# A change to a kernel

A Trainium2 kernel in Tile. Each change is traced through the code before it is run; then its result is given, and at the end why.

## The inputs

From the reference program:

~~~python
D_MODEL = 2048
BATCH = 1
SEQ = 256
DEPTH = 1
MLA_HEADS = 8
QK_NOPE = 128
QK_ROPE = 64
V_HEAD = 128
Q_LORA = 512
KV_LORA = 512
ROPE_THETA = 10000.0
Q_BLOCK = 128
GDN_HEADS = 8
GDN_DK = 128
GDN_DV = 128
CONV_WIDTH = 4
CHUNK = 64
GDN_QK = GDN_HEADS * GDN_DK
GDN_V = GDN_HEADS * GDN_DV
CONV_CH = 2 * GDN_QK + GDN_V
D_FF = ((8 * D_MODEL // 3 + 255) // 256) * 256
EPS = 1e-6
IN_SIZES = (Q_LORA, KV_LORA, QK_ROPE, GDN_QK, GDN_QK, GDN_V, GDN_V, GDN_HEADS, GDN_HEADS, 2 * D_MODEL)
IN_WIDTH = Q_LORA + KV_LORA + QK_ROPE + 2 * GDN_QK + 2 * GDN_V + 2 * GDN_HEADS + 2 * D_MODEL
GRID_W = 64
MIX_WIDTH = D_MODEL
CONV_WIDTH_2 = MIX_WIDTH // 2
NA_HEADS = 16
NA_HEAD_DIM = (MIX_WIDTH - CONV_WIDTH_2) // NA_HEADS
NA_WIDTH = NA_HEADS * NA_HEAD_DIM
CONV_KERNEL = 31
WIN_ROWS_MAX = 8
WIN_COLS = 16
D_FF_2 = 4 * D_MODEL
IN_COLS = 2 * CONV_WIDTH_2 + 3 * NA_WIDTH
RMS_EPS = 1e-6
LN_EPS = 1e-5
NEG_INF = -1e30
_drawn_inputs = setup_inputs
def setup_inputs(seed=0):
    out = dict(first_inputs(seed))
    for name, value in second_inputs(seed + 1).items():
        if name != "x":
            out[name + "_2"] = value
    return out
def setup_inputs(seed=0):
    import zlib
    import numpy as np
    out = dict(_drawn_inputs(seed))
    spreads = {}
    factors = {'b_ada': 4.874,
     'norm_mix': 8.0,
     'norm_ffn': 8.0,
     'q_a_norm': 8.0,
     'kv_a_norm': 8.0,
     'gdn_norm': 8.0,
     'b_dw_2': 4.215,
     'conv_ln_b_2': 7.949,
     'rpb_2': 8.0}
    for name, (base, spread) in spreads.items():
        noise = np.random.default_rng([zlib.crc32(name.encode()), seed]).standard_normal(out[name].shape)
        drawn = base * np.exp(spread * noise) if base else spread * noise
        out[name] = jnp.asarray(drawn.astype(out[name].dtype))
    for name, factor in factors.items():
        out[name] = (out[name] * factor).astype(out[name].dtype)
    return out
~~~

## The kernel

This version passes the check below. Parts that the changes do not touch are left out, as marked.

~~~python
from contextlib import ExitStack
import numpy as np
import concourse.bass as bass
import concourse.tile as tile
from concourse import mybir
F32 = mybir.dt.float32
F32R = mybir.dt.float32r
I32 = mybir.dt.int32
AF = mybir.ActivationFunctionType
ALU = mybir.AluOpType
AX = mybir.AxisListType
P = 128
T = 256
D = 2048
KT = D // P
NH = 8
UNIT = 1024
NS = 2
KGROUPS = ((0,), (1,), (2, 3), (4, 5), (6, 7), (8, 9), (10, 11), (12, 13), (14, 15))
NC = 12
HGROUPS = (range(0, 16), range(16, 32), range(32, 44))
EPS = 1e-6
NEG = -1e30
_VEC = {}
_off = 0
for _n, _w in (("c", 16), ("norm_mix", 16), ("norm_ffn", 16), ("b_ada", 96), ("final_norm", 16),
               ("pre_mix", 16), ("post_mix", 16), ("pre_mlp", 16), ("post_mlp", 16), ("q_a", 4),
               ("kv_a", 4), ("conv_w", 96), ("gdn_norm", 1), ("w_dw", 248), ("b_dw", 8),
               ("ln_g", 8), ("ln_b", 8), ("invf", 1), ("dt", 8), ("alog", 8), ("sel", 1)):
    _VEC[_n] = (_off, _w)
    _off += _w
NVEC = _off
RATE0 = 1.3
NGO = (16, 16, 16, 24)
RATES = (0.7, 0.7, 0.62, 1.8, 0.75, 3.5, 4.2, 2.3)
AHEAD = 2
CONSTS = ("ident", "tri", "rot", "causal")
MASKS = ("id", "lv0t", "lv0", "lv1", "lv2", "lv3", "lv4", "lv5")
def _const_array():
    i = np.arange(P)
    s, c = i[:, None], i[None, :]
    out = {"ident": s == c, "tri": s <= c}
    rot = np.zeros((P, P), np.float32)
    for b in range(0, P, 64):
        for r in range(32):
            rot[b + 32 + r, b + r] = -1.0
            rot[b + r, b + 32 + r] = 1.0
    out["rot"] = rot
    out["causal"] = np.where(c <= s, 0.0, NEG)
    for lv in range(6):
        b = 1 << lv
        out[f"lv{lv}"] = ((s // (2 * b)) == (c // (2 * b))) & ((s // b) % 2 == 0) & ((c // b) % 2 == 1)
    out["lv0t"], out["id"] = out["lv0"].T, out["ident"]
    half = lambda m: np.concatenate([m[:64, :64], m[64:, 64:]], axis=0)
    return np.concatenate([np.asarray(out[n], np.float32) for n in CONSTS]
                          + [np.asarray(half(out[n]), np.float32) for n in MASKS], axis=1)
def _blocks(w, order, width=P, UNIT=UNIT):
    k, n = w.shape
    t = w.reshape(k // P, P, n // width, width)
    ks = np.array([o[0] for o in order])
    cs = np.array([o[1] for o in order])
    per = UNIT // width
    assert len(order) % per == 0
    t = t[ks, :, cs, :].reshape(len(order) // per, per, P, width)
    return np.ascontiguousarray(t.transpose(0, 2, 1, 3)).reshape(len(order) // per, P, UNIT)
def _cols(v):
    return np.ascontiguousarray(v.reshape(-1, P).T)
def layout(I):
    I = {k: np.asarray(v) for k, v in I.items()}
    A = {}
    A["x"] = np.ascontiguousarray(I["x"][0].T.reshape(KT // 2, 2, P, T).transpose(0, 2, 1, 3)).reshape(KT // 2, P, 2 * T)
    A["pos"] = np.ascontiguousarray(np.broadcast_to(I["positions"][0][None, :], (P, T)))
    invf = (np.float32(1.0) / np.power(np.float32(10000.0), np.arange(0, 64, 2, dtype=np.float32) / np.float32(64.0)))
    sel = np.zeros((P, 1), np.float32)
    sel[::32] = 1.0
    vec = {
        "c": _cols(I["c"][0]), "norm_mix": _cols(I["norm_mix"][0]), "norm_ffn": _cols(I["norm_ffn"][0]),
        "b_ada": _cols(I["b_ada"][0]), "final_norm": _cols(I["final_norm"]),
        "pre_mix": _cols(I["pre_mix_g_2"][0]), "post_mix": _cols(I["post_mix_g_2"][0]),
        "pre_mlp": _cols(I["pre_mlp_g_2"][0]), "post_mlp": _cols(I["post_mlp_g_2"][0]),
        "q_a": _cols(I["q_a_norm"][0]), "kv_a": _cols(I["kv_a_norm"][0]),
        "conv_w": I["conv_w"][0].reshape(4, 24, P).transpose(2, 1, 0).reshape(P, 96),
        "gdn_norm": I["gdn_norm"][0].reshape(P, 1),
        "w_dw": I["w_dw_2"][0].reshape(31, 8, P).transpose(2, 1, 0).reshape(P, 248),
        "b_dw": _cols(I["b_dw_2"][0]), "ln_g": _cols(I["conv_ln_g_2"][0]), "ln_b": _cols(I["conv_ln_b_2"][0]),
        "invf": np.tile(invf, 4)[:, None], "dt": np.broadcast_to(I["dt_bias"][0], (P, 8)),
        "alog": np.broadcast_to(I["A_log"][0], (P, 8)), "sel": sel,
    }
    A["vec"] = np.ascontiguousarray(np.concatenate([vec[n] for n in _VEC], axis=1), dtype=np.float32)
    A["const"] = _const_array()
    wa = I["w_ada"][0]
    scsh = lambda o, n: [wa[:, D + o:D + o + n], wa[:, o:o + n]]
    A["adas"] = _blocks(np.concatenate(sum([scsh(P * q, P) for q in range(NS)], []), 1), [(k, q) for q in range(NS) for k in range(KT)], 256)
    pairs = sum([scsh(256 * q, 256) for q in range(NS // 2, 8)], [])
    A["ada0"] = _blocks(np.concatenate(pairs, 1), [(k, q) for q in range(8 - NS // 2) for k in range(KT)], 512, 512)
    A["adaf"] = _blocks(wa[:, 3 * D:4 * D], [(k, q) for q in range(4) for k in range(KT)], 512)
    A["ada1"] = _blocks(np.concatenate([wa[:, 2 * D:3 * D], wa[:, 4 * D:]], 1), [(k, q) for q in range(12) for k in range(KT)], 512)
    wi = I["w_in"][0]
    first = np.concatenate([wi[:, :1024], wi[:, 4160:5184], wi[:, 5200:]], 1)
    A["wk"] = _blocks(first, [(k, c) for g in KGROUPS for c in range(NC) for k in g], 512)
    parts = [wi[:, 1024:1088], wi[:, 5184:5200], np.zeros((D, 48), np.float32)]
    for h in range(NH):
        for b in (1088, 2112, 3136):
            parts.append(wi[:, b + 128 * h:b + 128 * h + 128])
    A["wq"] = _blocks(np.concatenate(parts, 1), [(k, c) for c in range(25) for k in range(KT)])
    uq = I["w_uq"][0].reshape(512, 8, 192)
    parts = []
    for h in range(0, 8, 2):
        parts += [uq[:, h, 128:], uq[:, h + 1, 128:], uq[:, h, :128], uq[:, h + 1, :128]]
    A["wuq"] = _blocks(np.concatenate(parts, 1), [(k, c) for c in range(12) for k in range(4)])
    ukv = I["w_ukv"][0].reshape(512, 8, 2, 128)
    A["wuk"] = _blocks(ukv[:, :, 0].reshape(512, 1024), [(k, c) for c in range(8) for k in range(4)])
    A["wuv"] = _blocks(ukv[:, :, 1].reshape(512, 1024), [(k, c) for c in range(2) for k in range(4)], 512)
    A["woab"] = _blocks(np.concatenate([I["w_o_mla"][0], I["w_o_gdn"][0]], 0),
                        [(k + 8 * u, c) for u in range(2) for c in range(4) for k in range(8)], 512)
    A["wo"] = _blocks(I["w_o"][0], [(k, c) for k in range(16) for c in range(4)] + [(k, c) for c in range(4, 16) for k in range(16)])
    wgu = I["w_gate_up"][0]
# ... lines 118 to 132 left out
    dc = np.clip(w[None] - w[:, None], -15, 15) + 15
    bias = np.where(inside, I["rpb_2"][0][:, dr, dc], np.float32(NEG)).astype(np.float32)
    A["bias"] = np.ascontiguousarray(bias.reshape(16, 2, P, T).transpose(0, 2, 1, 3)).reshape(16, P, 2 * T)
    return A
def emit(nc, tc, st, a):
    V, S, G, PE = nc.vector, nc.scalar, nc.gpsimd, nc.tensor
    sb = st.enter_context(tc.tile_pool(name="sb", bufs=1))
    pp = st.enter_context(tc.tile_pool(name="pp", bufs=1, space=bass.MemoryType.PSUM))
    dr = st.enter_context(tc.tile_pool(name="dr", bufs=1, space=bass.MemoryType.DRAM))
    NB = {"raw": 6, "hi": 3, "lo": 3, "H": 16, "G": 16, "Y": 16, "Z": 2, "zt": 4, "up": 2, "th": 2, "s2": 6, "qk": 2,
          "yi": 2, "kk": 2, "k1": 7, "ca": 2, "tx": 4, "vb": 1, "og": 1, "sa": 2, "ada": 1}
    AS = {"acc": "k1", "rb": "k1", "wT": "k1", "S": "k1", "qe": "k1"}
    cnt = [0]
    def tl(tag, shape=(P, T), dt=F32, bufs=None):
        cnt[0] += 1
        slot = AS.get(tag, tag)
        return sb.tile(list(shape), dt, tag=slot, name=f"{tag}{cnt[0]}", bufs=bufs or NB[slot])
    spare = {}
    def half(tag):
        if tag in spare:
            return spare.pop(tag)
        t = tl(tag, (P, 2 * T))
        spare[tag] = t[:, T:]
        return t[:, :T]
    def sm(n, dt=F32):
        return tl("sm", (P, n), dt, bufs=24)
    PB = {"ps": 4, "ax": 3, "O": 1}
    def ps(tag, n=T):
        cnt[0] += 1
        return pp.tile([P, n], F32, tag=tag, name=f"{tag}{cnt[0]}", bufs=PB[tag])
    def one(name, shape, dt=F32):
        return sb.tile(list(shape), dt, tag=name, name=name, bufs=1)
    vec = one("vec", (P, NVEC))
    S.dma_start(vec, a["vec"])
    const = one("const", (P, P * len(CONSTS) + 64 * len(MASKS)))
    cn = {n: const[:, P * i:P * i + P] for i, n in enumerate(CONSTS)}
    for i, n in enumerate(MASKS):
        cn[n] = const[:, P * len(CONSTS) + 64 * i:P * len(CONSTS) + 64 * i + 64]
    ident = cn["ident"]
    def vc(name, i=0, n=1):
        return vec[:, _VEC[name][0] + i:_VEC[name][0] + i + n]
    ones = one("ones", (P, P))
    G.memset(ones, 1.0)
    filler, credit, rate = [], [0.0], [0.0]
    def pump():
        credit[0] += rate[0]
        while credit[0] >= 1.0:
            credit[0] -= 1.0
            if not step():
                credit[0] = 0.0
    def step():
        while filler:
            try:
                next(filler[0])
                return True
            except StopIteration:
                filler.pop(0)
        return False
    def drain():
        while step():
            pass
    def merge(*gens):
        live = [[0.0, i, gen] for i, gen in enumerate(gens)]
        while live:
            e = min(live, key=lambda e: e[:2])
            try:
                e[0] += next(e[2])
            except StopIteration:
                live.remove(e)
    class Stream:
        def __init__(self, name, width=P, tag="raw"):
            self.src, self.w, self.i, self.u, self.ready, self.tag = a[name], width, UNIT, 0, [], tag
            self.size = a[name].shape[-1]
        def unit(self):
            raw = tl(self.tag, (P, self.size))
            nc.sync.dma_start(raw, self.src[self.u])
            self.u += 1
            return raw
        def ahead(self, n=1):
            for _ in range(n):
                raw = self.unit()
                hi, lo = tl("hi", (P, UNIT), F32R), tl("lo", (P, UNIT), F32R)
                nh = 1
                for i in range(nh):
                    sl = slice(UNIT * i // nh, UNIT * (i + 1) // nh)
                    S.activation(hi[:, sl], raw[:, sl], AF.Copy)
                    V.tensor_tensor(lo[:, sl], raw[:, sl], hi[:, sl].bitcast(F32), op=ALU.subtract)
                self.ready.append((hi, lo))
        def next(self):
            if self.i == UNIT:
                if not self.ready:
                    self.ahead()
                self.hi, self.lo = self.ready.pop(0)
                self.i = 0
                pump()
            sl = slice(self.i, self.i + self.w)
            self.i += self.w
            return self.hi[:, sl], self.lo[:, sl]
    HI, LO = slice(0, T), slice(T, 2 * T)
    def mm(out, stream, x, first, last):
        wh, wl = stream.next()
        PE.matmul(out, wh, x[:, HI], start=first, stop=False)
        PE.matmul(out, wh, x[:, LO], start=False, stop=False)
        PE.matmul(out, wl, x[:, HI], start=False, stop=last)
    turn = {}
    def mm2(out, stream, x, first, last):
        wh, wl = stream.next()
        name = id(out.tensor)
        turn[name] = wide = first or not turn[name]
        if wide:
            PE.matmul(out, wh, x, start=first, stop=False)
        PE.matmul(out[:, LO], wl, x[:, HI], start=False, stop=last and wide)
        if not wide:
            PE.matmul(out, wh, x, start=False, stop=last)
    def proj(out, stream, xs, mm=mm):
        for i, x in enumerate(xs):
            mm(out, stream, x, i == 0, i == len(xs) - 1)
    def proj_g(out, stream, xs, mm=mm):
        for i, x in enumerate(xs):
            mm(out, stream, x, i == 0, i == len(xs) - 1)
            yield 0.35
    def proj_tok_g(outs, stream, xs):
        n = len(xs)
        for i, x in enumerate(xs):
            wh, wl = stream.next()
            for j, out in enumerate(outs):
                h = slice(P * j, P * j + P)
                l = slice(T + P * j, T + P * j + P)
                PE.matmul(out, x[:, h], wh, start=(i == 0), stop=False)
                PE.matmul(out, x[:, h], wl, start=False, stop=False)
                PE.matmul(out, x[:, l], wh, start=False, stop=(i == n - 1))
            yield 1.36
    def proj_tok(outs, stream, xs):
        for _ in proj_tok_g(outs, stream, xs):
            pass
    def split(tag, src, scale=None):
        t = tl(tag, (P, 2 * T), F32R)
        if scale is None:
            S.activation(t[:, HI], src, AF.Copy)
            V.tensor_tensor(t[:, LO], src, t[:, HI].bitcast(F32), op=ALU.subtract)
        else:
            S.activation(t[:, HI], src, AF.Copy, scale=scale)
            V.scalar_tensor_tensor(t[:, LO], src, scale, t[:, HI].bitcast(F32), op0=ALU.mult, op1=ALU.subtract)
        return t
    def newton(src, n, mul, eps):
        v = sm(n)
        if isinstance(eps, float):
            V.tensor_scalar(v, src, mul, eps, op0=ALU.mult, op1=ALU.add)
        else:
            V.scalar_tensor_tensor(v, src, mul, eps, op0=ALU.mult, op1=ALU.add)
        return rsqrt(v, n)
# ... lines 284 to 286 left out
        V.tensor_scalar(i1, v.bitcast(I32), 1, None, op0=ALU.logical_shift_right)
        V.tensor_scalar(y.bitcast(I32), i1, -1, 0x5F1FFFF9, op0=ALU.mult, op1=ALU.add)
        c = 0.703952253
        V.tensor_tensor(t, y, y, op=ALU.mult)
        V.scalar_tensor_tensor(t, t, -c, v, op0=ALU.mult, op1=ALU.mult)
        V.scalar_tensor_tensor(y, t, c * 2.38924456, y, op0=ALU.add, op1=ALU.mult)
        V.tensor_tensor(t, y, y, op=ALU.mult)
        V.tensor_tensor(t, t, v, op=ALU.mult)
        V.tensor_scalar(w, t, 0.375, -1.25, op0=ALU.mult, op1=ALU.add)
        V.tensor_tensor(w, w, t, op=ALU.mult)
        V.scalar_tensor_tensor(y, w, 1.875, y, op0=ALU.add, op1=ALU.mult)
        return y
    class SumSq:
        def __init__(self):
            self.terms = []
        def add(self, src, scale=1.0):
            if len(self.terms) == 2:
                G.tensor_tensor(self.terms[0], self.terms[0], self.terms[1], op=ALU.add)
                self.terms.pop()
            q = tl("th" if self.terms else "acc")
            S.activation(q, src, AF.Square, scale=scale)
            self.terms.append(q)
    def tok_sums(sums):
        p = ps("ax")
        for i, s in enumerate(sums):
            terms = s.terms if isinstance(s, SumSq) else s
            for j in range(2):
                for n, t in enumerate(terms):
                    PE.matmul(p[:, 2 * i + j:2 * i + j + 1], t[:, P * j:P * j + P], ones[:, 0:1],
                              start=(n == 0), stop=(n == len(terms) - 1))
        return p[:, :2 * len(sums)]
    def bcast(out, r):
        for j in range(2):
            PE.transpose(out[:, P * j:P * j + P], r[:, j:j + 1].to_broadcast([P, P]), ident)
    def bcast_ps(r):
        p = ps("ax")
        bcast(p, r)
        return p
    def bcast_sb(r):
        p = ps("ax")
        bcast(p, r)
        t = tl("rb")
        S.activation(t, p, AF.Copy)
        return t
    mv = one("mv", (P, 96))
    cact = one("cact", (P, 16))
    def ada_pe(stream, chunks):
        n = P * len(chunks)
        p = ps("O", n)
        for k in range(0, KT, 4):
# ... lines 337 to 342 left out
            for g in range(4):
                o = n * g % stream.size
                PE.matmul(p[32 * g:32 * g + 32, :], cact[:, k + g:k + g + 1].to_broadcast([P, 32]),
                          w[n * g // stream.size][:, o:o + n], start=(k == 0), stop=(k == KT - 4), tile_position=(0, 32 * g))
        s = tl("ada", (P, n))
        S.activation(s, p, AF.Copy)
        ada_fin(s, chunks, vc("sel"))
        yield
    def ada_dve(stream, chunks):
# ... lines 352 to 363 left out
        yield
        ada_fin(s, chunks, ones[:, 0:1])
        yield
    def ada_fin(s, chunks, rhs):
        q = ps("ax")
        for i in range(len(chunks)):
            PE.matmul(q[:, i:i + 1], s[:, P * i:P * i + P], rhs, start=True, stop=True)
        n = len(chunks) // 2
        for i in (0, n):
            c = chunks[i]
            V.tensor_tensor(mv[:, c:c + n], q[:, i:i + n], vc("b_ada", c, n), op=ALU.add)
    tc_ = sm(16)
    S.activation(tc_, vc("c", 0, 16), AF.Tanh, scale=0.5)
    V.scalar_tensor_tensor(tc_, tc_, 1.0, vc("c", 0, 16), op0=ALU.add, op1=ALU.mult)
    V.tensor_scalar(cact, tc_, 0.5, None, op0=ALU.mult)
    x = []
    acc = None
    for k in range(KT // 2):
# ... lines 382 to 388 left out
        else:
            V.tensor_tensor(acc, acc, s, op=ALU.add)
    S.dma_start(ident, a["const"][:, :P])
    def modulate(src, rb, norm, sc, sh):
        g = sm(1)
        V.scalar_tensor_tensor(g, mv[:, sc:sc + 1], 1.0, norm, op0=ALU.add, op1=ALU.mult)
        t = tl("ca")
        V.scalar_tensor_tensor(t, src, g, rb, op0=ALU.mult, op1=ALU.mult)
        h = tl("H", (P, 2 * T), F32R)
        S.activation(h[:, HI], t, AF.Identity, bias=mv[:, sh:sh + 1])
        V.scalar_tensor_tensor(h[:, LO], t, mv[:, sh:sh + 1], h[:, HI].bitcast(F32), op0=ALU.add, op1=ALU.subtract)
        return h
    adas, ada0, wk = Stream("adas"), Stream("ada0", tag="Y"), Stream("wk", 512)
    h = []
    def ada_group(ks):
        if ks[0] < NS:
            for k in ks:
                yield from ada_pe(adas, [16 + k, k])
        else:
            for k in ks[::2]:
                yield from ada_pe(ada0, [16 + k, 17 + k, k, k + 1])
        for k in ks:
            h.append(modulate(x[k], rb, vc("norm_mix", k), 16 + k, k))
    start = ada_group(KGROUPS[0])
    rb = bcast_sb(newton(tok_sums([[acc[:, :T], acc[:, T:]]]), 2, 1.0 / D, EPS))
    filler.append(start)
    ltok = [[tl(n, (P, 512)) for n in c] for c in (("kk", "kk"), ("vb", "Z"))]
    ztok = [[tl("zt", (P, 512)) for _ in range(2)] for _ in range(2)]
    gtok = [[tl("G", (P, 512)) for _ in range(2)] for _ in range(8)]
    gkept = [[dr.tile([P, 512], F32, tag=f"g{c}{j}", name=f"gkept{c}{j}", bufs=1) for j in range(2)] for c in range(8)]
    accs = ltok + ztok + gtok
    lsq = sm(4)
    for gi, ks in enumerate(KGROUPS):
        drain()
        if gi + 1 < len(KGROUPS):
            nx = KGROUPS[gi + 1]
            filler.append(ada_group(nx))
            rate[0] = (4 * len(nx) if nx[0] < NS else 2 * len(nx)) / (6 * len(ks)) * RATE0
        for c in range(NC):
            if gi == 0 and c == 4:
                S.dma_start(const[:, P:], a["const"][:, P:])
            outs = [ps("ps", 512) for _ in range(2)]
            proj_tok(outs, wk, [h[k] for k in ks])
            for j in range(2):
                d = accs[c][j]
                if gi == 0:
                    S.activation(d, outs[j], AF.Copy)
                else:
                    V.tensor_tensor(d, outs[j], d, op=ALU.add)
                if gi < len(KGROUPS) - 1:
                    continue
                if c < 2:
                    t = tl("og", (P, 512))
                    S.activation(t, d, AF.Square, accum_out=lsq[:, 2 * c + j:2 * c + j + 1])
                elif c < 4:
                    t = tl("og", (P, 512))
                    S.activation(t, d, AF.Tanh, scale=0.5)
                    V.scalar_tensor_tensor(d, t, 1.0, d, op0=ALU.add, op1=ALU.mult)
                else:
                    S.activation(d, d, AF.Tanh, scale=0.5)
                    S.dma_start(gkept[c - 4][j], d)
    drain()
    ada1, adaf = Stream("ada1"), Stream("adaf")
    for q in range(4):
        filler.append(ada_dve(ada1, [32 + 4 * q + i for i in range(4)]))
    for q in range(4):
        filler.append(ada_dve(adaf, [48 + 4 * q + i for i in range(4)]))
    for q in range(4):
        filler.append(ada_dve(ada1, [64 + 4 * q + i for i in range(4)]))
    rate[0] = RATES[0]
    wq = Stream("wq")
    pm = ps("ps")
    proj(pm, wq, h)
    mz = tl("Z", (P, 512))
    misc = mz[:, :T]
    S.activation(misc, pm, AF.Copy)
    pt = ps("ax")
    for j in range(2):
        PE.transpose(pt[:, P * j:P * j + P], misc[:, P * j:P * j + P], ident)
    lg = one("lg", (P, 2, 16))
    V.tensor_copy(lg, pt.rearrange("p (j c) -> p j c", j=2)[:, :, 64:80])
    beta, g, ab, nb, ex, u, ln = [one(n, (P, 2, 8)) for n in ("beta", "g", "ab", "nb", "ex", "u", "ln")]
    S.activation(beta, lg[:, :, 0:8], AF.Tanh, scale=0.5)
    V.tensor_scalar(beta, beta, 0.5, 0.5, op0=ALU.mult, op1=ALU.add)
    V.tensor_tensor(g, lg[:, :, 8:16], vc("dt", 0, 8)[:, None, :].to_broadcast([P, 2, 8]), op=ALU.add)
    V.tensor_scalar(nb, g, -1.0, None, op0=ALU.mult)
    V.tensor_tensor(ab, g, nb, op=ALU.max)
    S.activation(ex, ab, AF.Exp, scale=-1.0)
    V.tensor_scalar(u, ex, 1.0, None, op0=ALU.add)
    S.activation(ln, u, AF.Ln)
    V.scalar_tensor_tensor(nb, u, -1.0, ex, op0=ALU.add, op1=ALU.subtract)
    V.reciprocal(ab, u)
    V.tensor_tensor(nb, nb, ab, op=ALU.mult)
    V.tensor_tensor(ln, ln, nb, op=ALU.subtract)
    V.scalar_tensor_tensor(g, g, 0.0, ln, op0=ALU.max, op1=ALU.add)
    ea = sm(8)
    S.activation(ea, vc("alog", 0, 8), AF.Exp)
    V.tensor_scalar(ea, ea, -1.0, None, op0=ALU.mult)
    V.tensor_tensor(g, g, ea[:, None, :].to_broadcast([P, 2, 8]), op=ALU.mult)
    pg = ps("ax")
    PE.matmul(pg[:, 0:16], cn["tri"], g.rearrange("p j c -> p (j c)"), start=True, stop=True)
    PE.matmul(pg[:, 16:32], ones, g.rearrange("p j c -> p (j c)"), start=True, stop=True)
    cum, kdf, bef = [one(n, (P, 2, 8)) for n in ("cum", "kdf", "bef")]
    f16 = lambda t: t.rearrange("p j c -> p (j c)")
    V.tensor_copy(f16(cum), pg[:, 0:16])
    V.tensor_tensor(f16(kdf), pg[:, 16:32], f16(cum), op=ALU.subtract)
    S.activation(kdf, kdf, AF.Exp)
    S.activation(bef, cum, AF.Exp)
    V.tensor_tensor(bef, bef, beta, op=ALU.mult)
    hb, ncum = one("hb", (P, 2, 8)), one("ncum", (P, 2, 8))
    V.tensor_scalar(ncum, cum, -1.0, None, op0=ALU.mult)
    V.tensor_scalar(hb, beta, 0.5, None, op0=ALU.mult)
    yb = []
    HALF = (slice(0, P), slice(P, T))
    R2 = (slice(0, 64), slice(64, P))
    AJ = [(i, j) for i in range(2) for j in range(2)]
    gn = one("gn", (P, 1))
    V.tensor_scalar(gn, vc("gdn_norm"), 0.5, None, op0=ALU.mult)
    def by_head(t, hp):
        return t[:, :, 2 * hp:2 * hp + 2].rearrange("p j a -> p a j")
    def conv4(c, out):
        p = ps("ps", 2 * T)
        yield from proj_g(p, wq, h, mm2)
        t = tl("th")
        S.activation(t, p[:, LO], AF.Copy)
        up = tl("up", (P, T + 32))
        G.memset(up[:, 0:3], 0.0)
        V.tensor_tensor(up[:, 3:3 + T], p[:, HI], t, op=ALU.add)
        y = tl("s2")
        S.activation(y, up[:, 3:3 + T], AF.Copy, scale=vc("conv_w", 4 * c + 3))
        for i in range(3):
            V.scalar_tensor_tensor(y, up[:, i:i + T], vc("conv_w", 4 * c + i), y, op0=ALU.mult, op1=ALU.add)
        t = tl("th")
        S.activation(t, y, AF.Tanh, scale=0.5)
        v3 = lambda q: q.rearrange("p (j c) -> p j c", j=2)
        V.scalar_tensor_tensor(out, v3(t), 1.0, v3(y), op0=ALU.add, op1=ALU.mult)
    W = one("wide", (P, 2, 2, P))
    G.memset(W, 0.0)
    W4 = W.rearrange("p a j c -> p (a j) c")
    held = {}
    def pair_in(hp):
        kq, v2 = tl("raw", (P, 2, 2, 2, P)), tl("G", (P, 2, 2, P))
        held[hp] = kq, v2
        for i in range(2):
            hd = 2 * hp + i
            yield from conv4(hd, kq[:, i, :, 1, :])
            yield from conv4(8 + hd, kq[:, i, :, 0, :])
            yield from conv4(16 + hd, v2[:, i])
    def pair_mid(hp):
        kq, v2 = held[hp]
        L, aT, qe = tl("G", (P, 2, 2, P)), tl("G", (P, 2, 2, P)), tl("qe", (P, 2, P))
        p = ps("ax", 512).rearrange("p (a j c) -> p a j c", a=2, j=2)
        for i, j in AJ:
            PE.transpose(p[:, i, j], cum[:, j, 2 * hp + i:2 * hp + i + 1].to_broadcast([P, P]), ident)
        S.activation(qe, p[:, :, 1], AF.Exp)
        for i, j in AJ:
            hd = 2 * hp + i
            S.activation(L[:, i, j], p[:, i, j], AF.Relu, bias=ncum[:, j, hd:hd + 1])
            S.activation(aT[:, i, j], p[:, i, j], AF.Relu, bias=cum[:, j, hd:hd + 1], scale=-1.0)
        S.activation(L, L, AF.Exp, scale=-1.0)
        S.activation(aT, aT, AF.Exp, scale=-1.0)
        f4 = lambda t: t.rearrange("p a j c -> p (a j) c")
        G.tensor_tensor(f4(aT), f4(aT), cn["tri"][:, None, :].to_broadcast([P, 4, P]), op=ALU.mult)
        G.tensor_tensor(qe, qe, kq[:, :, 1, 1, :], op=ALU.mult)
        yield 1.0
        ssk, ssq = sm(4), sm(4)
        junk = tl("og", (P, 512))
        pk = ps("ax", 512).rearrange("p (a j c) -> p a j c", a=2, j=2)
        for i, j in AJ:
            PE.transpose(pk[:, i, j], kq[:, i, j, 0, :], ident)
        for n, (i, j) in enumerate(AJ):
            S.activation(junk[:, P * n:P * n + P], pk[:, i, j], AF.Square, accum_out=ssk[:, n:n + 1])
        yield 1.0
        r4 = lambda t: t.rearrange("p (a j) -> p a j", a=2)
        ir, bk, kf = sm(4), sm(4), sm(4)
        V.tensor_scalar(ir, ssk, 4 * EPS, None, op0=ALU.add)
        V.reciprocal(ir, ir)
        V.tensor_tensor(r4(bk), by_head(beta, hp), r4(ir), op=ALU.mult)
        V.tensor_copy(r4(kf)[:, :, 0], by_head(kdf, hp)[:, :, 0])
        V.tensor_tensor(r4(kf)[:, :, 1], by_head(bef, hp)[:, :, 1], r4(ir)[:, :, 1], op=ALU.mult)
        kk = tl("kk", (P, 2, 2, P))
        V.tensor_tensor(f4(kk), f4(pk), kf[:, :, None].to_broadcast([P, 4, P]), op=ALU.mult)
        for i in range(2):
            p = ps("ax", 512).rearrange("p (j w c) -> p j w c", j=2, w=2)
            for j in range(2):
                PE.matmul(p[:, j].rearrange("p w c -> p (w c)"), kq[:, i, j, 0, :],
                          kq[:, i, j].rearrange("p w c -> p (w c)"), start=True, stop=True)
            for j in range(2):
                V.scalar_tensor_tensor(L[:, i, j], p[:, j, 0], bk[:, 2 * i + j:2 * i + j + 1], L[:, i, j], op0=ALU.mult, op1=ALU.mult)
            V.tensor_tensor(aT[:, i], p[:, :, 1], aT[:, i], op=ALU.mult)
            yield 1.0
        Q = [(i, j, b) for i, j in AJ for b in range(2)]
        c64 = lambda b: slice(64 * b, 64 * b + 64)
        def tx():
            t = tl("G", (P, 2, 4, 64))
            return t, t[:, 0].rearrange("p (a j) c -> p a j c", a=2), t[:, 1].rearrange("p (a j) c -> p a j c", a=2)
        def yi():
            t = tl("yi", (P, 4, 64))
            return t, t.rearrange("p (a j) c -> p a j c", a=2)
        p = ps("ax", 512).rearrange("p (a j c) -> p a j c", a=2, j=2)
        for i, j in AJ:
            PE.transpose(p[:, i, j], L[:, i, j], ident)
        TX, Tm, Xm = tx()
        m4 = lambda n, R: cn[n][R, None, :].to_broadcast([64, 4, 64])
        for b, R in enumerate(R2):
            V.tensor_tensor(TX[R, 0], f4(p)[R, :, c64(b)], m4("lv0", R), op=ALU.mult)
            G.tensor_tensor(TX[R, 1], f4(L)[R, :, c64(b)], m4("lv0t", R), op=ALU.mult)
        e8 = TX.rearrange("p w n c -> p (w n) c")
        V.tensor_tensor(e8, cn["id"][:, None, :].to_broadcast([P, 8, 64]), e8, op=ALU.subtract)
        yield 1.0
        for lv in range(1, 6):
            Y, Yv = yi()
            p = ps("ax", T).rearrange("p (a j c) -> p a j c", a=2, j=2)
            for i, j, b in Q:
                R = R2[b]
                PE.matmul(p[R, i, j], L[R, i, j, c64(b)], Tm[R, i, j], start=True, stop=True, tile_position=(64 * b, 64 * b))
            V.tensor_tensor(Y, f4(p), cn[f"lv{lv}"][:, None, :].to_broadcast([P, 4, 64]), op=ALU.mult)
            yield 1.2
            p = ps("ax", 512).rearrange("p (w n c) -> p w n c", w=2, n=4)
            for i, j, b in Q:
                R, n = R2[b], 2 * i + j
                PE.matmul(p[R, 0, n], Xm[R, i, j], Yv[R, i, j], start=True, stop=True, tile_position=(64 * b, 64 * b))
                if lv < 5 or b == 0:
                    PE.matmul(p[R, 1, n], Yv[R, i, j], Xm[R, i, j], start=True, stop=True, tile_position=(64 * b, 64 * b))
            if lv < 5:
                Tn, Tm, Xm = tx()
                V.tensor_tensor(Tn, TX, p, op=ALU.subtract)
                TX = Tn
            else:
                X1, X1v = yi()
                V.tensor_tensor(X1[R2[0]], TX[R2[0], 1], p[R2[0], 1], op=ALU.subtract)
                for b in (1, 0):
                    V.tensor_tensor(W4[R2[b], :, c64(b)], TX[R2[b], 0], p[R2[b], 0], op=ALU.subtract)
            yield 1.2
            if lv == 2:
                pv = ps("ax", 512).rearrange("p (n c) -> p n c", n=4)
                for n, (i, j) in enumerate(AJ):
                    PE.transpose(pv[:, n], v2[:, i, j], ident)
                r = newton(ssk, 4, 1.0, 4 * EPS)
                V.tensor_tensor(r4(r), r4(r), by_head(hb, hp), op=ALU.mult)
                vb = tl("vb", (P, 4, P))
                V.tensor_tensor(vb, pv, r[:, :, None].to_broadcast([P, 4, P]), op=ALU.mult)
                yield 1.0
            if lv == 3:
                pq = ps("ax", 512).rearrange("p (n c) -> p n c", n=4)
                for n, (i, j) in enumerate(AJ):
                    PE.transpose(pq[:, n], kq[:, i, j, 1, :], ident)
                junk = tl("og", (P, 512))
                for n in range(4):
                    S.activation(junk[:, P * n:P * n + P], pq[:, n], AF.Square, accum_out=ssq[:, n:n + 1])
                eq = tl("eq", (P, 4), bufs=2)
                V.tensor_scalar(eq, ssq, EPS * P, 4 * EPS * EPS * P, op0=ALU.mult, op1=ALU.add)
                yield 1.0
        p = ps("ax", T).rearrange("p (a j c) -> p a j c", a=2, j=2)
        A, B = R2
        for i, j in AJ:
            PE.matmul(p[A, i, j], L[B, i, j, A], W[B, i, j, B], start=True, stop=True, tile_position=(64, 0))
        Y, Yv = yi()
        S.activation(Y[A], p[A].rearrange("p a j c -> p (a j) c"), AF.Copy)
        yield 1.0
        p = ps("ax", T).rearrange("p (a j c) -> p a j c", a=2, j=2)
        for i, j in AJ:
            PE.matmul(p[A, i, j], X1v[A, i, j], Yv[A, i, j], start=True, stop=True, tile_position=(0, 0))
        S.activation(W4[A, :, B], p[A].rearrange("p a j c -> p (a j) c"), AF.Copy, scale=-1.0)
        yield 1.0
        wT = tl("wT", (P, 2, P))
        p = ps("ax").rearrange("p (a c) -> p a c", a=2)
        for i in range(2):
            PE.matmul(p[:, i], kk[:, i, 1], W[:, i, 1], start=True, stop=True)
        S.activation(wT, p, AF.Copy, scale=-1.0)
        vn = tl("Y", (P, 2, 2, P))
        p = ps("ax", 512).rearrange("p (n c) -> p n c", n=4)
        for n, (i, j) in enumerate(AJ):
            PE.matmul(p[:, n], W[:, i, j], vb[:, n], start=True, stop=True)
        S.activation(f4(vn), p, AF.Copy)
        held[hp] = vn, wT, qe, kk, aT, eq
        yield 1.0
    def pair_out(hp):
        vn, wT, qe, kk, aT, eq = held.pop(hp)
        f4 = lambda t: t.rearrange("p a j c -> p (a j) c")
        p = ps("ax").rearrange("p (a c) -> p a c", a=2)
        for i in range(2):
            PE.matmul(p[:, i], kk[:, i, 0], vn[:, i, 0], start=True, stop=True)
        Sm = tl("S", (P, 2, P))
        V.tensor_copy(Sm, p)
        yield 1.0
        p = ps("ax").rearrange("p (a c) -> p a c", a=2)
        for i in range(2):
            PE.matmul(p[:, i], wT[:, i], Sm[:, i], start=True, stop=True)
        V.tensor_tensor(vn[:, :, 1], p, vn[:, :, 1], op=ALU.add)
        yield 1.0
        O = ps("O", 512).rearrange("p (a j c) -> p a j c", a=2, j=2)
        for i in range(2):
            PE.matmul(O[:, i, 0], aT[:, i, 0], vn[:, i, 0], start=True, stop=True)
            PE.matmul(O[:, i, 1], aT[:, i, 1], vn[:, i, 1], start=True, stop=False)
            PE.matmul(O[:, i, 1], qe[:, i], Sm[:, i], start=False, stop=True)
        yield 1.0
        so = sm(4)
        og = tl("og", (P, 2, 2, P))
        for n, (i, j) in enumerate(AJ):
            S.activation(og[:, i, j], O[:, i, j], AF.Square, accum_out=so[:, n:n + 1])
        r = newton(so, 4, 1.0 / P, eq)
        yield 2.0
        for n, (i, j) in enumerate(AJ):
            hd = 2 * hp + i
            z = ztok[hd // 4][j][:, P * (hd % 4):P * (hd % 4) + P]
            V.scalar_tensor_tensor(og[:, i, j], O[:, i, j], r[:, n:n + 1], z, op0=ALU.mult, op1=ALU.mult)
        yield 1.0
        p = ps("ax", 512)
        for n, (i, j) in enumerate(AJ):
            PE.transpose(p[:, P * n:P * n + P], og[:, i, j], ident)
        for i in range(2):
            yb.append(split("Y", p[:, T * i:T * i + T], gn))
        yield 1.0
    lat = []
    def latents():
        r = newton(lsq, 4, 1.0 / 512, EPS)
        for c, nm in enumerate(("q_a", "kv_a")):
            for j in range(2):
                V.tensor_scalar(ltok[c][j], ltok[c][j], r[:, 2 * c + j:2 * c + j + 1], None, op0=ALU.mult)
            xs = []
            for i in range(4):
                p = ps("ax")
                for j in range(2):
                    PE.transpose(p[:, HALF[j]], ltok[c][j][:, P * i:P * i + P], ident)
                xs.append(split("Y", p, vc(nm, i)))
                yield 1.0
            lat.append(xs)
    cs = tl("Z", (P, 512))
    cos, sin = cs[:, :T], cs[:, T:]
    def rotary_tables():
# ... lines 720 to 734 left out
        PI = 3.1415925
# ... lines 736 to 738 left out
        V.tensor_tensor(nr, ang, nr, op=ALU.max)
# ... lines 740 to 742 left out
    def rope(dst, src, n):
        p = ps("ax")
        PE.matmul(p[:n], cn["rot"][:n, :n], src, start=True, stop=True)
        t = tl("th")
        V.tensor_tensor(t[:n], p[:n], sin[:n], op=ALU.mult)
        G.tensor_tensor(dst, src, cos[:n], op=ALU.mult)
        G.tensor_tensor(dst, dst, t[:n], op=ALU.add)
    kpe = mz[:, T:]
    def shared_key():
        rope(kpe[0:64], misc[0:64], 64)
        V.tensor_copy(kpe[64:128], kpe[0:64])
        yield 1.0
    wuv, wuq, wuk = Stream("wuv", 512), Stream("wuq"), Stream("wuk")
    vt = [None, None]
    def values():
        vt[:] = [[half("Y") for _ in range(4)] for _ in range(2)]
        for c in range(2):
            outs = [ps("ps", 512) for _ in range(2)]
            yield from proj_tok_g(outs, wuv, lat[1])
            for j in range(2):
                for i in range(2):
                    S.activation(vt[j][2 * c + i], outs[j][:, T * i:T * i + T], AF.Copy)
            yield 1.0
    ya = []
    sc = 192.0 ** -0.5
    def attend(hd, qn, qp, kn, r0):
        R = slice(r0, r0 + 64)
        pT = [tl("tx"), tl("tx")]
        for qt in range(2):
            n = P * (qt + 1)
            qs = HALF[qt]
            p = ps("ax")
            PE.matmul(p[:, :n], qn[:, qs], kn[:, :n], start=True, stop=False)
            PE.matmul(p[:, :n], qp[R, qs], kpe[R, :n], start=False, stop=True, tile_position=(r0, 0))
            s = tl("sa")
            m, z = sm(1), sm(1)
            V.tensor_tensor_reduce(s[:, :n], p[:, :n], mask[:, P - P * qt:], 1.0, -3e38, op0=ALU.add, op1=ALU.max, accum_out=m)
            V.tensor_scalar(m, m, -sc, None, op0=ALU.mult)
            yield 2.0
            S.activation(s[:, :n], s[:, :n], AF.Exp, bias=m, scale=sc, accum_out=z)
            V.reciprocal(z, z)
            S.activation(s[:, :n], s[:, :n], AF.Copy, scale=z)
            yield 1.0
            pt = ps("ax")
            for j in range(qt + 1):
                PE.transpose(pt[:, HALF[j]], s[:, HALF[j]], ident)
            for j in range(qt + 1):
                S.activation(pT[j][:, qs], pt[:, HALF[j]], AF.Copy)
            yield 1.0
        o = ps("ax")
        e = HALF[hd % 2]
        PE.matmul(o[:, :P], vt[0][hd // 2][:, e], pT[0][:, :P], start=True, stop=True)
        PE.matmul(o[:, P:], vt[0][hd // 2][:, e], pT[0][:, P:], start=True, stop=False)
        PE.matmul(o[:, P:], vt[1][hd // 2][:, e], pT[1][:, P:], start=False, stop=True)
        ya.append(split("G", o))
    def queries(hp, out):
        p = ps("ps")
# ... lines 800 to 804 left out
            p = ps("ps")
# ... lines 806 to 808 left out
            p = ps("ps")
# ... lines 810 to 813 left out
    def chain(*gens):
        for gen in gens:
            yield from gen
    wab, wo = Stream("woab", 512), Stream("wo")
    def gate_tiles(c, u):
        out = []
        for j in range(2):
            t = tl("H", (P, 512))
            nc.sync.dma_start(t, gkept[c + 4 * u][j])
            out.append(t)
        return out
    mixt = []
    def mla_out():
        for c in range(4):
            g = gate_tiles(c, 0)
            outs = [ps("ps", 512) for _ in range(2)]
            yield from proj_tok_g(outs, wab, ya)
            for j in range(2):
                V.scalar_tensor_tensor(g[j], g[j], 1.0, outs[j], op0=ALU.add, op1=ALU.mult)
            mixt.append(g)
# ... lines 834 to 836 left out
    G.memset(mask[:, :P], 0.0)
    S.activation(mask[:, P:], cn["causal"], AF.Copy)
    merge(pair_mid(0), pair_in(1), *[attend(*t) for t in todo[0]], queries(1, todo[1]))
    merge(pair_mid(1), pair_out(0), pair_in(2), *[attend(*t) for t in todo[1]], queries(2, todo[2]))
# ... lines 841 to 846 left out
    for c in range(4):
        nx = gate_tiles(c + 1, 1) if c < 3 else None
        outs = [ps("ps", 512) for _ in range(2)]
# ... lines 850 to 853 left out
        for i in range(4):
            p = ps("ax")
            for j in range(2):
                PE.transpose(p[:, HALF[j]], g[j][:, P * i:P * i + P], ident)
            mix.append(split("G", p, 0.5))
        g = nx
# ... lines 860 to 867 left out
    first = [ps("ps", 2 * T) for _ in range(4)]
# ... lines 869 to 875 left out
            p = ps("ps", 2 * T)
# ... lines 877 to 885 left out
    h, first = [], [ps("ps", 2 * T) for _ in range(4)]
# ... lines 887 to 890 left out
    ss = [SumSq(), SumSq()]
    fg = one("fg", (P, 16))
    V.tensor_tensor(fg, vc("final_norm", 0, 16), vc("pre_mix", 0, 16), op=ALU.mult)
    h2 = []
# ... lines 895 to 897 left out
    for gi, ks in enumerate(HGROUPS):
        hid = []
        for c in ks:
            if c < 2:
                pg, pu = first[2 * c:2 * c + 2]
            else:
                pg, pu = ps("ps", 2 * T), ps("ps", 2 * T)
                proj(pg, wgu, h, mm2)
                proj(pu, wgu, h, mm2)
            g, u, t = tl("tx"), tl("tx"), tl("th")
            S.activation(g, pg[:, LO], AF.Copy)
            V.tensor_tensor(g, pg[:, HI], g, op=ALU.add)
            S.activation(t, g, AF.Tanh, scale=0.5)
            S.activation(u, pu[:, LO], AF.Copy)
            V.tensor_tensor(u, pu[:, HI], u, op=ALU.add)
# ... lines 913 to 916 left out
        for m in range(16):
            p = ps("ps", 2 * T)
# ... lines 919 to 921 left out
            if gi == 2:
                ss[0].add(x[m])
                ss[1].add(x[m], scale=vc("final_norm", m))
                h2.append(split("H", x[m], fg[:, m:m + 1]))
    pss = tok_sums(ss)
# ... lines 927 to 933 left out
    rq = tl("rb")
    S.activation(rq, rb2, AF.Copy, scale=0.125)
    r12 = one("r12", (P, 4))
    V.tensor_copy(r12[:, 0:2], r2)
    V.tensor_copy(r12[:, 2:4], r1)
    wag, wv2, wqk = Stream("wag"), Stream("wv2", 512), Stream("wqk")
    cv = []
    def conv31(i, up, y):
        S.activation(y, up[:, 0:T], AF.Copy, scale=vc("w_dw", 31 * i))
        for k in range(1, 31):
            yield
            V.scalar_tensor_tensor(y, up[:, k:k + T], vc("w_dw", 31 * i + k), y, op0=ALU.mult, op1=ALU.add)
        S.activation(y, y, AF.Identity, bias=vc("b_dw", i), scale=0.5)
        if i == 1:
            sumc.append(tl("acc"))
            G.tensor_tensor(sumc[0], cv[0], y, op=ALU.add)
        elif i:
            G.tensor_tensor(sumc[0], sumc[0], y, op=ALU.add)
        yield
    sumc, yc = [], []
    def layer_norm():
        pmean = ps("ax")
        PE.matmul(pmean, ones, sumc[0], start=True, stop=True)
        ss = SumSq()
        for i in range(8):
# ... lines 959 to 964 left out
        for i in range(8):
# ... lines 966 to 968 left out
            t = tl("th")
            S.activation(t, cv[i], AF.Tanh, scale=0.5)
            V.scalar_tensor_tensor(cv[i], t, 1.0, cv[i], op0=ALU.add, op1=ALU.mult)
            yc.append(split("G", cv[i], 0.5))
            yield
    rate[0] = RATES[3]
    for i in range(8):
        pg, pa = ps("ps"), ps("ps")
        proj(pg, wag, h2)
        proj(pa, wag, h2)
        if i == 7:
            wv2.ahead(2)
        t, s = tl("th"), tl("ca")
        V.tensor_tensor(s, pg, rb2, op=ALU.mult)
        S.activation(t, s, AF.Tanh, scale=0.5)
        s = tl("ca")
        V.tensor_tensor(s, pa, rb2, op=ALU.mult)
# ... lines 986 to 995 left out
    for c in range(2):
        outs = [ps("ps", 512) for _ in range(2)]
# ... lines 998 to 1000 left out
        for j in range(2):
            for i in range(2):
                S.activation(vn2[j][2 * c + i], outs[j][:, T * i:T * i + T], AF.Copy, scale=r12[:, j:j + 1])
    rate[0] = RATES[6]
    def na_in(hp, out):
        for tag, r in (("qk", rq), ("ca", rb2)):
            p = ps("ps")
            yield from proj_g(p, wqk, h2)
            t = tl(tag)
            V.tensor_tensor(t, p, r, op=ALU.mult)
            out.append(t)
    def na_head(hd, qf, kf, o):
        i = hd % 2
        R = slice(64 * i, 64 * i + 64)
        bi = tl("Z", (P, 512))
        S.dma_start(bi, a["bias"][hd])
        pT = [tl("tx"), tl("tx")]
        for qt in range(2):
            qs = slice(P * qt, P * qt + P)
            p = ps("ax")
            PE.matmul(p, qf[R, qs], kf[R, :], start=True, stop=True, tile_position=(64 * i, 0))
            s = tl("s2")
            m, z = sm(1), sm(1)
            V.tensor_tensor_reduce(s, p, bi[:, T * qt:T * qt + T], 1.0, -3e38, op0=ALU.add, op1=ALU.max, accum_out=m)
            V.tensor_scalar(m, m, -1.0, None, op0=ALU.mult)
            yield 1.7
            S.activation(s, s, AF.Exp, bias=m, accum_out=z)
            V.reciprocal(z, z)
            S.activation(s, s, AF.Copy, scale=z)
            yield 1.5
            pt = ps("ax")
            for j in range(2):
                PE.transpose(pt[:, P * j:P * j + P], s[:, P * j:P * j + P], ident)
            for j in range(2):
                S.activation(pT[j][:, qs], pt[:, P * j:P * j + P], AF.Copy)
            yield 1.0
        e = slice((64 * hd) % 256, (64 * hd) % 256 + 64)
        for j in range(2):
            PE.matmul(o[R, :], vn2[j][hd // 4][:, e], pT[j], start=(j == 0), stop=(j == 1), tile_position=(0, 64 * i))
        yield 1.0
    yy = []
# ... lines 1042 to 1055 left out
        p = ps("ps")
# ... lines 1057 to 1066 left out
        p = ps("ps")
        proj(p, wo2, yc)
        V.tensor_tensor(mx[m], p, mx[m], op=ALU.add)
# ... lines 1070 to 1074 left out
    first = [ps("ps", 2 * T) for _ in range(4)]
# ... lines 1076 to 1081 left out
    for m in range(16):
        ss.add(x[m])
    e4 = one("e4", (P, 2))
    v4 = sm(2)
    V.tensor_scalar(v4, tok_sums([ss]), 1.0 / D, EPS, op0=ALU.mult, op1=ALU.add)
    V.scalar_tensor_tensor(e4, v4, EPS, v4, op0=ALU.mult, op1=ALU.mult)
    f, ft, ss = [], [], SumSq()
    v3w = lambda t: t.rearrange("p (j c) -> p j c", j=2)
    for gi in range(4):
        hid = []
# ... lines 1092 to 1095 left out
                p = ps("ps", 2 * T)
# ... lines 1097 to 1102 left out
        for m in range(16):
            p = ps("ps", 2 * T)
# ... lines 1105 to 1117 left out
            if gi == 3:
                ss.add(f[m])
                S.activation(f[m], f[m], AF.Copy, scale=vc("post_mlp", m))
    rb = bcast_ps(newton(tok_sums([ss]), 2, 1.0 / D, e4))
    for i in range(8):
# ... lines 1123 to 1125 left out
def kernel(**inputs):
# ... lines 1127 to 1130 left out
    a = {n: nc.dram_tensor(n, v.shape, mybir.dt.from_np(v.dtype), kind="ExternalInput").ap() for n, v in arrays.items()}
    a["out"] = nc.dram_tensor("out", (KT // 2, P, 2 * T), F32, kind="ExternalOutput").ap()
# ... lines 1133 to 1139 left out
~~~

## The check

Each version is built for the chip and then run in the instruction-level simulator with its race detector on. The run must end, and the outputs must be finite and agree with the reference within bounds. A version can fail by a data race, a semaphore race, a deadlock, NaN or inf, wrong values, a read of memory that it has not written, or a refusal by the build. The simulator fills memory that was never written with NaN and refuses most reads of bytes that still belong to an earlier tile. Tile gives a tile its slot at its first write; tiles of one tag take their slots in the order in which the code first writes them, while other ready work may be reordered; a deadlock over slots is found when the kernel is built. The race detector takes semaphore waits and drains, with what follows from them, as order. Queue order serves between TensorE's matmuls and transposes, except in the row-tile case below; on another engine it does not order a compute instruction's write after an earlier compute instruction's read, whatever the distance. It also counts as data races, when nothing orders them, two engines on one PSUM bank and 32-partition quadrant, reads included; two matmuls from different row tiles of one tiling mode into one bank and quadrant; and two Pool instructions in which different Q7 cores both read or both write the same 16 partitions, the cores being counted from each operand's start partition. A wait on an engine's compute instruction covers its earlier compute instructions. Most reads of SBUF or PSUM bytes last written under another tensor's name are refused, padding included.

## Change 1, to the kernel above

~~~diff
--- before.py
+++ after.py
@@ -34,12 +34,13 @@
 NGO = (16, 16, 16, 24)
 RATES = (0.7, 0.7, 0.62, 1.8, 0.75, 3.5, 4.2, 2.3)
 AHEAD = 2
-CONSTS = ("ident", "tri", "rot", "causal")
+CONSTS = ("ident", "tri", "trib", "rot", "causal")
 MASKS = ("id", "lv0t", "lv0", "lv1", "lv2", "lv3", "lv4", "lv5")
 def _const_array():
     i = np.arange(P)
     s, c = i[:, None], i[None, :]
-    out = {"ident": s == c, "tri": s <= c}
+    same = (s // 64) == (c // 64)
+    out = {"ident": s == c, "tri": s <= c, "trib": same & (s <= c)}
     rot = np.zeros((P, P), np.float32)
     for b in range(0, P, 64):
         for r in range(32):
@@ -486,14 +487,23 @@
     V.tensor_scalar(ea, ea, -1.0, None, op0=ALU.mult)
     V.tensor_tensor(g, g, ea[:, None, :].to_broadcast([P, 2, 8]), op=ALU.mult)
     pg = ps("ax")
-    PE.matmul(pg[:, 0:16], cn["tri"], g.rearrange("p j c -> p (j c)"), start=True, stop=True)
-    PE.matmul(pg[:, 16:32], ones, g.rearrange("p j c -> p (j c)"), start=True, stop=True)
-    cum, kdf, bef = [one(n, (P, 2, 8)) for n in ("cum", "kdf", "bef")]
     f16 = lambda t: t.rearrange("p j c -> p (j c)")
+    LOW, HIGH = slice(0, 64), slice(64, P)
+    PE.matmul(pg[:, 0:16], cn["trib"], f16(g), start=True, stop=True)
+    PE.matmul(pg[:, 16:32], ones[LOW], f16(g)[LOW], start=True, stop=True)
+    PE.matmul(pg[:, 32:48], ones[HIGH], f16(g)[HIGH], start=True, stop=True, tile_position=(64, 0))
+    cum, kdf, bef, tot0, cumt, nfull = [one(n, (P, 2, 8)) for n in ("cum", "kdf", "bef", "tot0", "cumt", "nfull")]
     V.tensor_copy(f16(cum), pg[:, 0:16])
-    V.tensor_tensor(f16(kdf), pg[:, 16:32], f16(cum), op=ALU.subtract)
+    V.tensor_copy(f16(tot0), pg[:, 16:32])
+    V.tensor_tensor(f16(kdf), pg[:, 32:48], f16(cum), op=ALU.subtract)
+    V.tensor_tensor(kdf[LOW], tot0[LOW], kdf[LOW], op=ALU.add)
+    V.tensor_tensor(cumt[LOW], cum[LOW], tot0[LOW], op=ALU.subtract)
+    V.tensor_copy(cumt[HIGH], cum[HIGH])
+    V.tensor_copy(bef[LOW], cum[LOW])
+    V.tensor_tensor(bef[HIGH], cum[HIGH], tot0[HIGH], op=ALU.add)
+    V.tensor_scalar(nfull, bef, -1.0, None, op0=ALU.mult)
     S.activation(kdf, kdf, AF.Exp)
-    S.activation(bef, cum, AF.Exp)
+    S.activation(bef, bef, AF.Exp)
     V.tensor_tensor(bef, bef, beta, op=ALU.mult)
     hb, ncum = one("hb", (P, 2, 8)), one("ncum", (P, 2, 8))
     V.tensor_scalar(ncum, cum, -1.0, None, op0=ALU.mult)
@@ -540,11 +550,15 @@
         p = ps("ax", 512).rearrange("p (a j c) -> p a j c", a=2, j=2)
         for i, j in AJ:
             PE.transpose(p[:, i, j], cum[:, j, 2 * hp + i:2 * hp + i + 1].to_broadcast([P, P]), ident)
-        S.activation(qe, p[:, :, 1], AF.Exp)
+        A, B = R2
+        S.activation(qe[:, :, A], p[:, :, 1, A], AF.Exp)
         for i, j in AJ:
             hd = 2 * hp + i
-            S.activation(L[:, i, j], p[:, i, j], AF.Relu, bias=ncum[:, j, hd:hd + 1])
-            S.activation(aT[:, i, j], p[:, i, j], AF.Relu, bias=cum[:, j, hd:hd + 1], scale=-1.0)
+            if j:
+                S.activation(qe[:, i, B], p[:, i, 1, B], AF.Exp, bias=tot0[:, 1, hd:hd + 1])
+            for C, bl, bt in ((A, nfull, cum), (B, ncum, cumt)):
+                S.activation(L[:, i, j, C], p[:, i, j, C], AF.Relu, bias=bl[:, j, hd:hd + 1])
+                S.activation(aT[:, i, j, C], p[:, i, j, C], AF.Relu, bias=bt[:, j, hd:hd + 1], scale=-1.0)
         S.activation(L, L, AF.Exp, scale=-1.0)
         S.activation(aT, aT, AF.Exp, scale=-1.0)
         f4 = lambda t: t.rearrange("p a j c -> p (a j) c")
@@ -640,7 +654,6 @@
                 V.tensor_scalar(eq, ssq, EPS * P, 4 * EPS * EPS * P, op0=ALU.mult, op1=ALU.add)
                 yield 1.0
         p = ps("ax", T).rearrange("p (a j c) -> p a j c", a=2, j=2)
-        A, B = R2
         for i, j in AJ:
             PE.matmul(p[A, i, j], L[B, i, j, A], W[B, i, j, B], start=True, stop=True, tile_position=(64, 0))
         Y, Yv = yi()
~~~

### Trace

1. Hunks in order.
- `CONSTS` gains `"trib"` at index 2. The `const` tile and the `a["const"]` array each grow by 128 fp32 columns, and `rot`, `causal` and the masks shift by 128.
- `_const_array` builds `trib = same & (s <= c)`.
- Gate setup: the one matmul with `ones` becomes two with K=64, on partitions 0-63 and 64-127, writing `pg[:, 16:32]` and `pg[:, 32:48]`. `pg` is one `ax` PSUM tile. New bufs=1 tiles are `tot0`, `cumt` and `nfull`. `kdf` and `bef` are built by half.
- `pair_mid`: `A, B = R2` moves up; `qe`, `L` and `aT` are written by column halves with different bias tiles.
- The later `A, B = R2` is removed.

2. Is every constant still found where it lies? `cn` is built by `enumerate(CONSTS)`, the masks start at `P * len(CONSTS)`, and `_const_array` concatenates by the same tuples. `ident` remains index 0, so `S.dma_start(ident, a["const"][:, :P])` and `S.dma_start(const[:, P:], a["const"][:, P:])` between them cover 5·128 + 8·64 = 1152 columns. `tri` stays for `cn["tri"]` in the `aT` mask. `trib` is a bool array cast to float32. The second load is issued at gi 0, c 4, before any reader. Closed. Growth is 512 bytes per partition plus three tiles of 64 bytes before padding, which is small.

3. Is the block-local sum right? Matmul forms lhsT.T @ rhs, so column c of `trib` gives the sum of g[s] for s <= c in the same 64-block. Partition 0 gets g[0], partition 63 gets g[0..63], partition 64 gets g[64] alone, and partition 127 gets g[64..127]. `ones[LOW]` is [64,128], so `tot0` lands on all 128 partitions; `ones[HIGH]` likewise gives the second block's total.

4. Derived values. Call the full cumulative sum F.
- `kdf`: `pg[:, 32:48] - cum`; rows 0-63 then gain `tot0`, so both halves equal total - F.
- `cumt`: low rows F - tot0, high rows the local sum, so it is F - tot0 everywhere.
- `bef`: low `cum`, high `cum + tot0`, so it is F. `nfull` is taken before `S.activation(bef, bef, AF.Exp)` overwrites it, and Tile tracks that write after read.
Every half of the three tiles is written before a read. Each Vector instruction has its SBUF inputs starting on the same partition, 0 or 64, and at most one PSUM tensor input. Nothing wrong in these lines.

5. `pair_mid` halves. `p[.., c]` is local cum of column c.
- Columns 0-63: local equals F, and L uses bias `nfull`: relu(F[c] - F[s]), right for every row.
- Columns 64-127, rows 64-127: `ncum` gives the local difference, which equals the full one. Rows 0-63 are above the diagonal; after Relu and Exp with scale -1 the value lies in (0, 1], and that block of L is not read by the diagonal solves `L[R, i, j, c64(b)]` or by `L[B, i, j, A]`.
- aT, columns 0-63: rows 0-63 use `cum`, right; rows 64-127 are bounded and zeroed by `tri`.
- aT, columns 64-127: `cumt` - local[c] = F[s] - F[c], right for all rows.
- `qe` is needed for j=1: columns 0-63 are exp(F), and 64-127 add bias `tot0[:, 1, hd:hd+1]`, a [P,1] operand present on every partition.
All of `L`, `aT` and `qe` is covered before the whole-tile Exp or multiply. `A, B` is bound before both uses in the function. Values agree.

6. The three gate matmuls on one bank.
`PE.matmul(pg[:, 0:16], cn["trib"], f16(g), start=True, stop=True)` has K=128.
`PE.matmul(pg[:, 16:32], ones[LOW], f16(g)[LOW], start=True, stop=True)` has K=64 on rows 0-63 of the array.
`PE.matmul(pg[:, 32:48], ones[HIGH], f16(g)[HIGH], start=True, stop=True, tile_position=(64, 0))` has K=64 on rows 64-127.
Bits first: each group is a single start-and-stop matmul on disjoint columns. A later start clears bits, not data, so 16:32 survives 32:48. Accumulation is safe.

7. Does anything order the second and third? Both write `pg`, which lies in one 2 KiB bank, and both have M=128 and therefore write all four quadrants. Their array rows are disjoint: tiles of 64 rows by 128 columns at (0, 0) and (64, 0), the same mode. The Trainium skill, on PSUM, says different row tiles may not access one bank at the same time and that software must keep them apart; different columns of the bank do not help, and the error or wrong sums follow. On the tensor engine it states that tiles in different row groups start a few nanoseconds apart and run concurrently.

8. Is there a hidden wait? Both matmuls read the same `g` and `ones`, so the third has no producer that the second does not already await. The first reader of `pg` is `V.tensor_copy(f16(cum), pg[:, 0:16])`, after all three. Tile leaves two TensorE instructions to queue order, which does not serve across row tiles. The rule asks that two row tiles of one mode do not write one bank and quadrant with nothing to order them, and here both share `pg`.

9. Could the two be of different modes? The second has no `tile_position`; its operands start at partition 0 with 64 rows, so its tile follows as (0, 0) with 64 rows. Only if a missing position meant the full array would the modes differ; no printed line says so. Compare `attend`: K=128 against 64 rows, different modes. In the level solves, `p[R, ...]` puts row tile 64b into quadrants of its own. So neither shows the new pattern to be safe.

10. Remaining places. Operand legality: `tile_position=(64, 0)` matches SBUF start partition 64 and PSUM start 0. Slots: `pg` is one `ax` tile as before, and the new SBUF tiles have own tags with bufs=1, so no slot cycle is added. The omitted lines (including lines of `rsqrt` and `queries`) are not changed.

11. Weighing: the arithmetic, coverage and space hold. The one fault is the unordered pair of 64-row matmuls in different row tiles writing the same bank and quadrants of `pg`, present on every schedule that keeps them adjacent without a wait, and none is required. The forecast is a data race reported at the gate matmuls; the remaining doubt is how the tile of the second matmul is derived.

Verdict before the run: it fails with a data race (chance of passing: 13 in 100).

### Result

The version was refused by the build.

~~~text
ValueError: Not enough space for pool "sb" with 207.90625 kb per partition, max_allocated=0 in MemoryType.SB. There was 207.8740234375 kb per partition left
  Pool allocated at kernel.py:140
  line 1146, in kernel: with tile.TileContext(nc) as tc, ExitStack() as st:
~~~

## Trying a fix

The build gives the size of pool "sb" as 207.90625 kb per partition against 207.8740234375 left: 212896 bytes against 212863, so 33 too many. `trib` adds 512 bytes to `const`, and `tot0`, `cumt` and `nfull` add 64 each: 704 in all, which step 2 calls small. Without them the pool needs 212192. A repair must free 33 bytes. `u`, `ex` and `ab` have the same shape and type, and their last printed reads come before `pg`; lending all three frees 192, where one would leave only 31 spare. The refusal also hides the fault of steps 7 and 8: the matmuls on `ones[LOW]` and `ones[HIGH]` share one bank. A second `ax` tile for the latter separates the row tiles and keeps the block-local sums.

~~~diff
--- before.py
+++ after.py
@@ -492,9 +492,11 @@
     PE.matmul(pg[:, 0:16], cn["trib"], f16(g), start=True, stop=True)
     PE.matmul(pg[:, 16:32], ones[LOW], f16(g)[LOW], start=True, stop=True)
-    PE.matmul(pg[:, 32:48], ones[HIGH], f16(g)[HIGH], start=True, stop=True, tile_position=(64, 0))
-    cum, kdf, bef, tot0, cumt, nfull = [one(n, (P, 2, 8)) for n in ("cum", "kdf", "bef", "tot0", "cumt", "nfull")]
+    pg1 = ps("ax")
+    PE.matmul(pg1[:, 0:16], ones[HIGH], f16(g)[HIGH], start=True, stop=True, tile_position=(64, 0))
+    cum, kdf, bef = [one(n, (P, 2, 8)) for n in ("cum", "kdf", "bef")]
+    tot0, cumt, nfull = u, ex, ab
     V.tensor_copy(f16(cum), pg[:, 0:16])
     V.tensor_copy(f16(tot0), pg[:, 16:32])
-    V.tensor_tensor(f16(kdf), pg[:, 32:48], f16(cum), op=ALU.subtract)
+    V.tensor_tensor(f16(kdf), pg1[:, 0:16], f16(cum), op=ALU.subtract)
     V.tensor_tensor(kdf[LOW], tot0[LOW], kdf[LOW], op=ALU.add)
     V.tensor_tensor(cumt[LOW], cum[LOW], tot0[LOW], op=ALU.subtract)
~~~

The pool falls to 212704 bytes, 159 under the limit. Tile orders each new write to `u`, `ex` and `ab` after the earlier reads. `pg` and `pg1` are two of three `ax` slots, and both are read soon after with no further `ax` tile needed, so no slot cycle arises. The two 64-row matmuls now write different banks. What remains is a possible later read of a lent tile in the left-out lines, or a fault in `pair_mid`; both look unlikely. Chance of passing: 86 in 100.

The patched version passed the check.

The run confirms that the pool now fits and that the patched version, not run on a chip, agrees with the reference. For the check it cures the space fault and keeps every block-local sum. It gives up three tiles of their own, so their writes wait for the earlier reads, and takes one more `ax` slot. No run tested `pg1` alone, and none showed the race it is meant to prevent.

## Why change 1 failed

The message names pool space as the cause: in a pool each tag takes its slots times its largest tile, after padding, and the sum must fit what the build has left. A `one` tile has a tag of its own, so its bytes stay taken after its last read. Before the change, 671 spare bytes protected these lines. Writing again to a tile already held adds nothing to that sum.

On a chip. The build refuses this version, so no program exists and nothing reaches a chip.

The trace in hindsight. Step 2 went wrong: "Growth is 512 bytes per partition plus three tiles of 64 bytes before padding, which is small." The growth was counted rightly but never set against the space left, and step 11 then stated that space holds and wrongly called the race the one fault. The printed shapes, summed by tag, come only 96 bytes below a nominal 208 KiB, which the Trainium skill gives only as approximate for SBUF. So even a full count would have left the fit in doubt. Step 10 looked at tags only for slot cycles.

The race of steps 6 to 9 was not run, because the build stopped first. By the PSUM rule on row tiles it is likely real. In the patched version the second row tile writes `pg1`, a PSUM tile of its own, so the pair no longer shares a bank.

To carry over. When a change widens the largest tile of a tag, adds slots or adds tiles with tags of their own in a nearly full SBUF pool, add up slots times padded largest tile for every tag, in bytes. A nominal limit that is only approximate leaves a margin of some tens of bytes unproved.
